# A change to a kernel

A Trainium2 kernel in raw Bass. Each change is traced through the code before it is run; then its result is given, and at the end why.

## The inputs

From the reference program:

~~~python
D_MODEL = 1024
BATCH = 1
SEQ = 1024
DEPTH = 1
EXPAND = 2
D_INNER = EXPAND * D_MODEL
D_CONV = D_INNER // 2
D_RET = D_INNER - D_CONV
RET_HEADS = 4
RET_QK_DIM = 256
RET_V_DIM = D_RET // RET_HEADS
CONV_WIDTH = 31
CHUNK = 128
ROPE_BASE = 10000.0
NORM_EPS = 1e-6
N_IN = 3 * D_CONV + 2 * RET_HEADS * RET_QK_DIM + 2 * D_RET
_first_inputs = first_inputs
_narrow_inputs = first_inputs
CHUNK_2 = 64
D_MIX = D_MODEL
HEAD_DIM = 64
GROUP_W = D_MIX // 4
A_GROUPS = GROUP_W // HEAD_DIM
A_BLOCK = 128
B_HEADS = GROUP_W // HEAD_DIM
B_PREV_CHUNKS = 8
B_BAND = (B_PREV_CHUNKS + 1) * CHUNK_2
REL_CLIP = 128
C_HEADS = GROUP_W // HEAD_DIM
IDX_HEADS = 8
IDX_DIM = 64
TOPK_MAX = 256
Q_BLOCK = 128
T5_BUCKETS = 32
T5_MAX_DIST = 128
N_MEM = 256
M_HEADS = GROUP_W // HEAD_DIM
DEEPNORM_ALPHA = (2 * DEPTH) ** 0.25
DEEPNORM_BETA = (8 * DEPTH) ** -0.25
LN_EPS = 1e-5
D_IN = sum(SPLITS)
_first_inputs_2 = second_inputs
_narrow_inputs_2 = second_inputs
CHUNK_3 = 64
D_FF = 2816
def setup_inputs(seed=0):
    out = dict(first_inputs(seed))
    for name, value in second_inputs(seed + 1).items():
        if name != "x":
            out[name + "_2"] = value
    for name, value in third_inputs(seed + 2).items():
        if name != "x":
            out[name + "_3"] = value
    return out
def setup_inputs(seed=0):
    import zlib
    import numpy as np
    out = dict(_drawn_inputs(seed))
    spreads = {}
    factors = {}
    for name, (base, spread) in spreads.items():
        noise = np.random.default_rng([zlib.crc32(name.encode()), seed]).standard_normal(out[name].shape)
        drawn = base * np.exp(spread * noise) if base else spread * noise
        out[name] = __import__('jax').numpy.asarray(drawn.astype(out[name].dtype))
    for name, factor in factors.items():
        out[name] = (out[name] * factor).astype(out[name].dtype)
    return out
~~~

## The kernel

This version passes the check below. Parts that the changes do not touch are left out, as marked.

~~~python
from contextlib import ExitStack
import numpy as np
import concourse.bass as bass
from concourse import mybir
F32 = mybir.dt.float32
F32R = mybir.dt.float32r
I32 = mybir.dt.int32
ACT = mybir.ActivationFunctionType
ALU = mybir.AluOpType
AXX = mybir.AxisListType.X
P = 128
S = 1024
D = 1024
KT = D // P
TT = S // P
# ... lines 16 to 56 left out
def build(nc, a, out):
# ... lines 58 to 70 left out
    with top:
# ... lines 72 to 969 left out
        ch_hi, ch_lo, ch_mm, ch_out, h2_lo_ok = (sem(x) for x in ("ch_hi", "ch_lo", "ch_mm", "ch_out", "h2_lo_ok"))
# ... lines 971 to 1194 left out
                    center(j, t)
                    if j == 1:
                        out_lows(dve, at0 + 7)
                dve.wait_ge(sd_ok, g + 1)
                nc.vector.reciprocal(rv1, sd2).then_inc(rv_ok, 1)
                dve.wait_ge(rv_ok, g + 1)
                for j, t in enumerate(tokens):
                    finish(j, t)
                    out_lows(dve, at0 + 8 + j)
            for t in O_GROUPS[-1]:
                low_part(t)
        row2 = at(148, "row2", [P, TT, N_R2])
        kmT = at(172.25, "kmT", [P, 2, MEM])
        vm = at(174.25, "vm", [P, 2, MEM])
        b_row = at(16, "b_row", [1, N_R2])
        tie = at(16, "tie", [P, S])
        counted = at(13, "counted", [P, 2, S], mybir.dt.uint8)
        iws = at(205, "iws", [P, TT, 8])
        small3 = at(205.25, "small3", [P, 80])
        top_i = at(15.5, "top_i", [P, 3, 6], I32)
        top_f = at(15.625, "top_f", [P, 2, 6])
        def chan(name, i=0):
            return T2[name][0] + i
        def chan_at(o):
            if chan("iq") <= o < chan("mq"):
                return 84 + 4 * (o - chan("iq"))
            return 100 if o == chan("ik") else 20 + 4 * (o - chan("mq")) if o >= chan("mq") else 84 + 4 * o
        chT = [at(chan_at(o), f"ch{o}", [P, S]) for o in range(25)]
        relu = at(104, "relu", [P, 2, S])
        mem_sb = at(84, "mem_sb", [P, 2, D])
        memT = at(92, "memT", [P, KT, MEM])
        w_km = at(100, "w_km", [P, 2, D])
        w_vm = at(108, "w_vm", [P, KT, MEM])
        NR0 = 384
        def row_buffers(n):
            width = N_R2 - NR0 if n else NR0
            return (at(116 + KT * width / 256, f"row_hi{n}", [P, KT, width], F32R),
                    at(116, f"row_raw{n}", [P, KT, width]), at(116, f"row_lo{n}", [P, KT, width], F32R))
        w_row = [row_buffers(n) for n in range(2)]
        SC_AT = {t: sum((u + 1) * P for u in range(2, t)) for t in range(2, TT)}
        choice = at(184.5, "choice", [P, sum((u + 1) * P for u in range(2, TT))])
        ch_raw = [wt[:, 0, :, :], wt[:, 1, :, :], at(201, "ch_raw", [P, KT, P])[:]]
        ch_part_lo = [at(kb, f"ch_lo{i}", [P, KT, P], F32R) for i, kb in enumerate((5, 9, 201))]
        ch_part_hi = [at(kb, f"ch_hi{i}", [P, KT, P], F32R) for i, kb in enumerate((177, 104, 108, 176.5, 180.5))]
        mem_in, kv_mm, kv_ok, memT_mm, memT_ok = (sem("mem_in"), sem("kv_mm"), sem("kv_ok"), sem("memT_mm"),
                                                  sem("memT_ok"))
        b_in, wr_in, row_hi, row_lo, row_mm, row_ok, bq_ok, iws_ok = (sem(x) for x in (
            "b_in", "wr_in", "row_hi", "row_lo", "row_mm", "row_ok", "bq_ok", "iws_ok"))
        lg_mm, relu_ok, acc_ok = sem("lg_mm"), sem("relu_ok"), sem("acc_ok")
        corner_set, counts_ok, step_ok, cand_ok, thr_ok, tie_step = (sem("top_" + x) for x in (
            "corner", "counts", "step", "cand", "thr", "tie"))
        QB = [chan("bq"), chan("bq", 1), chan("cq"), chan("cq", 1), chan("mq"), chan("mq", 1)] + \
            [chan("iq", i) for i in range(4)]
        logits = [(t, g) for t in range(2, TT) for g in range(8)]
        groups = [("iq", 4, ACT.Identity, 0.125), ("ik", 1, ACT.Identity, 1.0), ("cg", 2, ACT.Silu, 1.0),
                  ("a_u", 2, ACT.Gelu_apprx_tanh, 1.0), ("a_g", 2, ACT.Silu, 1.0), ("bq", 2, ACT.Identity, 0.125),
# ... lines 1251 to 1256 stand in the diff
        mixedT = at(52, "mixedT", [P, KT, S])
        wsT = at(136, "wsT", [P, HEADS, P])
        a_row = at(138, "a_row", [1, HEADS * P])
        a_g_bc = at(132, "a_g_bc", [P, MEM])
        a_b_bc = at(133, "a_b_bc", [P, MEM])
        a_in, a_gelu, a_sd, a_mv, a_v_ok, a_mm, a_own, ws_ok, a_mul, a_mixed = (sem(x) for x in (
            "a_in", "a_gelu", "a_sd", "a_mv", "a_v_ok", "a_mm", "a_own", "ws_ok", "a_mul", "a_mixed"))
        st6a = small3[:, 0:48].rearrange("p (t s) -> p t s", s=6)
        mva = small3[:, 48:64].rearrange("p (t s) -> p t s", s=2)
        sda, rva = small3[:, 64:72], small3[:, 72:80]
        def ch_hi_of(n):
            return ch_part_hi[n if n < 3 else 3 if n % 2 == 0 else 4]
        def channel_weights(sp, n):
            if n >= 3:
                sp.wait_ge(ch_mm, n - 2)
            sp.dma_start(ch_raw[n % 3], a["w_ch2"][channels[n][0], :, :].rearrange("p (k c) -> p k c", k=KT))\
                .then_inc(ch_w[n % 3], 16)
        def channel_high(act, n):
            act.wait_ge(ch_w[n % 3], 16 * (n // 3 + 1))
            if n >= 3:
                act.wait_ge(ch_mm, max(1, n - 1))
            nc.scalar.activation(ch_hi_of(n)[:], ch_raw[n % 3], ACT.Copy).then_inc(ch_hi, 1)
        def channel_step(pe, n, i):
            h, k = divmod(i, KT)
            if i == 0:
                pe.wait_ge(ch_lo, n + 1)
                used = [m for m in range(n) if CH_PAIR[m] == CH_PAIR[n]]
                if used:
                    pe.wait_ge(ch_out, used[-1] + 1)
            last = products(pair[CH_PAIR[n]][:, h, :], [ch_hi_of(n)[:, k, :], ch_part_lo[n % 3][:, k, :]],
                            [x[:, k, h * HALF:(h + 1) * HALF] for x in h2_parts], k, KT)
            if i == 2 * KT - 1:
                last.then_inc(ch_mm, 1)
        def channel(pe, n, h):
            for k in range(KT):
                channel_step(pe, n, h * KT + k)
        def mix_sync(sp):
            for n in range(3, 8):
                channel_weights(sp, n)
            sp.wait_ge(row_mm, TT)
            sp.dma_start(w_row[0][1][:], a["w_row2"][:, :, 0:NR0]).then_inc(wr_in, 16)
            channel_weights(sp, 8)
            channel_weights(sp, 9)
            sp.wait_ge(relu_ok, len(logits))
            sp.wait_ge(acc_ok, len(logits))
            sp.dma_start(mem_sb[:], a["mem"].rearrange("(m p) d -> p m d", p=P)).then_inc(mem_in, 16)
            sp.dma_start(w_km[:], a["w_km"].rearrange("o p k -> p o k")).then_inc(mem_in, 16)
            sp.dma_start(w_vm[:], a["w_vm"]).then_inc(mem_in, 16)
            sp.wait_ge(row_mm, 2 * TT)
            sp.dma_start(a_g_bc[:], bcast(a["a_ln_g"], 0, MEM)).then_inc(a_in, 16)
            sp.dma_start(a_b_bc[:], bcast(a["a_ln_b"], 0, MEM)).then_inc(a_in, 16)
            sp.dma_start(wsT[:], a["a_wsT"]).then_inc(a_in, 16)
            sp.dma_start(a_row[:], a["a_bs"]).then_inc(a_in, 16)
            for n in range(10, N_CH):
                channel_weights(sp, n)
        def mix_gpsimd(pool):
            for n in range(N_CH):
                pool.wait_ge(ch_hi, n + 1)
                nc.gpsimd.tensor_tensor(ch_part_lo[n % 3][:], ch_raw[n % 3], ch_hi_of(n)[:].bitcast(F32),
                                        ALU.subtract).then_inc(ch_lo, 1)
            pool.wait_ge(ch_mm, N_CH)
            for c in range(2):
                pool.wait_ge(a_mul, c + 1)
                nc.gpsimd.tensor_tensor(mixedT[:, c, :], chT[chan("a_u", c)][:], chT[chan("a_g", c)][:],
                                        ALU.mult).then_inc(a_mixed, 1)
        def row_bank(j):
            return pair[3 * (j % 4 // 2)][:, j % 2, :]
        def row_columns(n):
            return (NR0, N_R2) if n else (0, NR0)
        def mix_tensor(pe):
            def row_projection(step, n):
                c0, c1 = row_columns(n)
                pe.wait_ge(row_lo, step + 1)
                pe.wait_ge(b_in, 16)
                for t in range(TT):
                    j = step * TT + t
                    if t >= 4:
                        pe.wait_ge(row_ok, j - 3)
                    bank = row_bank(j)[:, 0:c1 - c0]
                    for k in range(KT):
                        products(bank, [x[:, k, t * P:(t + 1) * P] for x in h2_parts],
                                 [w_row[n][i][:, k, :] for i in (0, 2)], k, KT, last=False)
                    nc.tensor.matmul(bank, ones_row[:], b_row[:, c0:c1], start=False, stop=True).then_inc(row_mm, 1)
            for n in (3, 4):
                for h in range(2):
                    channel(pe, n, h)
            pe.wait_ge(ch_out, 3)
            row_projection(0, 1)
# ... lines 1345 to 1350 stand in the diff
                    pe.wait_ge(relu_ok, n - 1)
                for c0 in range(0, (t + 1) * P, HALF):
                    w = min(HALF, (t + 1) * P - c0)
                    for r in (0, 64):
                        last = nc.tensor.matmul(pair[(n + r // 64) % 3][:, c0 // HALF, 0:w],
                                                chT[chan("iq", g // 2)][r:r + 64, t * P:(t + 1) * P],
# ... lines 1357 to 1363 stand in the diff
            pe.wait_ge(ch_out, 7)
            row_projection(1, 0)
            pe.wait_ge(mem_in, 48)
            for m in range(2):
                for k in range(KT):
                    last = nc.tensor.transpose(pair[1 + m][:, k // 4, k % 4 * P:(k % 4 + 1) * P],
                                               mem_sb[:, m, k * P:(k + 1) * P], ident[:])
                last.then_inc(memT_mm, 1)
            pe.wait_ge(memT_ok, 2)
            for o in range(2):
                for k in range(KT):
                    last = nc.tensor.matmul(pair[1][:, o, 0:MEM], w_km[:, o, k * P:(k + 1) * P], memT[:, k, :],
                                            start=(k == 0), stop=(k == KT - 1))
                last.then_inc(kv_mm, 1)
            for m in range(2):
                for k in range(KT):
                    last = nc.tensor.matmul(pair[2][:, m, 0:MEM], memT[:, k, m * P:(m + 1) * P], w_vm[:, k, :],
                                            start=(k == 0), stop=(k == KT - 1))
                last.then_inc(kv_mm, 1)
            pe.wait_ge(row_ok, 2 * TT)
            for n in range(7, SGU_AT):
                if n == 9:
                    pe.wait_ge(kv_ok, 4)
                for h in range(2):
                    channel(pe, n, h)
            pe.wait_ge(ws_ok, 1)
            pe.wait_ge(ch_out, 18)
            for c in range(2):
                for half in range(2):
                    for i in range(2):
                        g = 2 * c + i
                        nc.tensor.matmul(pair[c][64 * i:64 * i + 64, half, :], ones_row[:, 0:64],
                                         a_row[:, g * P:(g + 1) * P].rearrange("p (o s) -> p o s", o=1).broadcast_to(
                                             [1, 4, P]), start=True, stop=False)
                for t in range(TT):
                    pe.wait_ge(a_v_ok, t + 1)
                    for i in range(2):
                        g = 2 * c + i
                        last = nc.tensor.matmul(pair[c][64 * i:64 * i + 64, t // 4, t % 4 * P:(t % 4 + 1) * P],
                                                row2[:, t, g * 64:(g + 1) * 64], wsT[:, g, :], start=False,
                                                stop=(t % 4 == 3))
                last.then_inc(a_mm, 1)
            for n in range(SGU_AT, N_CH):
                if n in (LATE, LATE + 1):
                    pe.wait_ge(a_mul, n - LATE + 1)
                for h in range(2):
                    channel(pe, n, h)
        def mix_scalar(act):
            def row_high(step, n):
                act.wait_ge(wr_in, 16 * (step + 1))
                nc.scalar.activation(w_row[n][0][:], w_row[n][1][:], ACT.Copy).then_inc(row_hi, 1)
            def evacuate(n):
                o, func, scale = channels[n]
                act.wait_ge(ch_mm, n + 1)
                nc.scalar.activation(chT[o][:], flat(pair[CH_PAIR[n]]), func, bias=col("b_in_2", o),
                                     scale=scale).then_inc(ch_out, 1)
            def row_evacuation(step, n):
                c0, c1 = row_columns(n)
                for t in range(TT):
                    j = step * TT + t
                    act.wait_ge(row_mm, j + 1)
                    nc.scalar.activation(row2[:, t, c0:c1], row_bank(j)[:, 0:c1 - c0], ACT.Copy).then_inc(row_ok, 1)
            act.wait_ge(h_ok, TT)
            row_high(0, 1)
            act.wait_ge(bq_ok, 1)
            for n in range(5):
                act.wait_ge(ch_mm, n + 1)
                if n == 0:
                    channel_high(act, 3)
                    channel_high(act, 4)
                if n >= 3:
                    channel_high(act, n + 2)
                evacuate(n)
            act.wait_ge(h2_out[0], 48)
            act.wait_ge(h2_out[1], 48)
            row_evacuation(0, 1)
            for n, (t, g) in enumerate(logits):
                act.wait_ge(lg_mm, n + 1)
                if n >= 2:
                    act.wait_ge(acc_ok, n - 1)
                w = (t + 1) * P
# ... lines 1445 to 1451 stand in the diff
            act.wait_ge(ch_mm, 7)
            channel_high(act, 8)
            evacuate(6)
            row_evacuation(1, 0)
            act.wait_ge(row_ok, 2 * TT)
            nc.scalar.activation(row2[:, :, 0:MEM], row2[:, :, 0:MEM], ACT.Gelu_apprx_tanh).then_inc(a_gelu, 1)
            for m in range(2):
                act.wait_ge(memT_mm, m + 1)
                nc.scalar.activation(memT[:, :, m * P:(m + 1) * P],
                                     flat(pair[1 + m]).rearrange("p (k s) -> p k s", s=P), ACT.Copy).then_inc(memT_ok, 1)
            for i in range(4):
                act.wait_ge(kv_mm, i + 1)
                nc.scalar.activation((kmT if i < 2 else vm)[:, i % 2, :], pair[1 + i // 2][:, i % 2, 0:MEM],
                                     ACT.Copy).then_inc(kv_ok, 1)
            for n in range(7, N_CH):
                act.wait_ge(ch_mm, n + 1)
                if n + 2 < N_CH:
                    channel_high(act, n + 2)
                if n < LATE:
                    evacuate(n)
                if n == 12:
                    act.wait_ge(a_mv, 1)
                    nc.scalar.activation(sda, mva[:, :, 1], ACT.Sqrt, bias=eps5[:]).then_inc(a_sd, 1)
            for n in range(LATE, N_CH):
                evacuate(n)
        def mix_vector(dve):
            chain = Count(dve, a_own)
            def row_low(step, n):
                dve.wait_ge(row_hi, step + 1)
                nc.vector.tensor_tensor(w_row[n][2][:], w_row[n][1][:], w_row[n][0][:].bitcast(F32),
                                        ALU.subtract).then_inc(row_lo, 1)
            def gate_statistics():
                dve.wait_ge(a_gelu, 1)
                for t in range(TT):
                    chain.mark(nc.vector.bn_stats(st6a[:, t, :], row2[:, t, 0:MEM]))
                chain.settle()
                for t in range(TT):
                    last = nc.vector.bn_aggr(mva[:, t, :], st6a[:, t, :])
                last.then_inc(a_mv, 1)
                dve.wait_ge(a_in, 64)
                nc.vector.memset(wsT[64:128, :, 0:64], 0.0).then_inc(ws_ok, 1)
                dve.wait_ge(a_mv, 1)
                for t in range(TT):
                    chain.mark(nc.vector.scalar_tensor_tensor(row2[:, t, 0:MEM], row2[:, t, 0:MEM], mva[:, t, 0:1],
                                                              a_g_bc[:], ALU.subtract, ALU.mult))
            def gate_norm():
                dve.wait_ge(a_sd, 1)
                chain.mark(nc.vector.reciprocal(rva, sda))
                chain.settle()
                for t in range(TT):
                    nc.vector.scalar_tensor_tensor(row2[:, t, 0:MEM], row2[:, t, 0:MEM], rva[:, t:t + 1], a_b_bc[:],
                                                   ALU.mult, ALU.add).then_inc(a_v_ok, 1)
            def gate_product(c):
                dve.wait_ge(a_mm, c + 1)
                dve.wait_ge(ch_out, 9)
                u = chT[chan("a_u", c)][:]
# ... lines 1508 to 1515 left out
                                        accum_out=found[:, t - 2:t - 1]).then_inc(counts_ok, 1)
            for n, o in enumerate(QB):
                last = nc.vector.tensor_scalar(col("b_in_2", o), col("b_in_2", o), 0.125, None, ALU.mult)
            last.then_inc(bq_ok, 1)
            row_low(0, 1)
            dve.wait_ge(row_ok, TT)
            nc.vector.tensor_scalar(iws[:], row2[:, :, R2["iw"][0]:N_R2], float(8 ** -0.5), None,
                                    ALU.mult).then_inc(iws_ok, 1)
            dve.wait_ge(iws_ok, 1)
            for n, (t, g) in enumerate(logits):
                w = (t + 1) * P
                sc = scores(t)
                dve.wait_ge(relu_ok, n + 1)
                if g == 0:
                    nc.vector.tensor_scalar(sc, relu[:, n % 2, 0:w], iws[:, t, g:g + 1], None,
                                            ALU.mult).then_inc(acc_ok, 1)
                else:
                    dve.wait_ge(acc_ok, n)
                    nc.vector.scalar_tensor_tensor(sc, relu[:, n % 2, 0:w], iws[:, t, g:g + 1], sc, ALU.mult,
                                                   ALU.add).then_inc(acc_ok, 1)
                if n == 18:
                    row_low(1, 0)
            dve.wait_ge(acc_ok, len(logits))
            for t in range(2, TT):
                last = nc.vector.memset(choice[0:64, SC_AT[t] + t * P + 64:SC_AT[t] + (t + 1) * P], 0.98 * LOWEST)
            last.then_inc(corner_set, 1)
            dve.wait_ge(corner_set, 1)
            found, room = top_f[:, 0, :], top_f[:, 1, :]
            thr, cand, step = top_i[:, 0, :], top_i[:, 1, :], top_i[:, 2, :]
            for t in range(2, TT):
                count(0, t, 0.0, ALU.is_ge)
            dve.wait_ge(counts_ok, 6)
            nc.vector.tensor_scalar(thr, found, TOPK - 0.5, 1.0, ALU.is_ge, ALU.subtract).then_inc(thr_ok, 1)
            dve.wait_ge(thr_ok, 1)
            nc.vector.tensor_scalar(cand, thr, 1 << 30, None, ALU.bitwise_xor).then_inc(cand_ok, 1)
            for n in range(31):
                bit = 30 - n
                dve.wait_ge(cand_ok, n + 1)
                for t in range(2, TT):
                    count(n + 1, t, cand[:, t - 2:t - 1].bitcast(F32), ALU.is_ge)
                dve.wait_ge(counts_ok, 6 * (n + 2))
                nc.vector.tensor_scalar(step, found, TOPK - 0.5, float(1 << bit), ALU.is_ge, ALU.mult).then_inc(step_ok, 1)
                dve.wait_ge(step_ok, n + 1)
                dve.wait_ge(thr_ok, n + 1)
                if bit:
                    nc.vector.scalar_tensor_tensor(cand, thr, 1 << (bit - 1), step, ALU.bitwise_xor,
                                                   ALU.bitwise_xor).then_inc(cand_ok, 1)
                nc.vector.tensor_tensor(thr, thr, step, ALU.bitwise_xor).then_inc(thr_ok, 1)
                if n == 8:
                    gate_statistics()
                if n == 12:
                    gate_norm()
                if n in (26, 28):
                    gate_product((n - 26) // 2)
            dve.wait_ge(thr_ok, 32)
            for t in range(2, TT):
# ... lines 1572 to 1577 stand in the diff
            least, room = top_i[:, 0, t - 2:t - 1].bitcast(F32), top_f[:, 1, t - 2:t - 1]
            dve.wait_ge(tie_step, n + 1)
            if i == 0:
                nc.vector.tensor_scalar(x, sc, least, None, ALU.is_equal).then_inc(tie_step, 1)
            elif i == 1:
                nc.vector.tensor_tensor_scan(out=x, data0=ones_col[:].broadcast_to([P, (t + 1) * P]), data1=x, initial=0.0,
                                             op0=ALU.mult, op1=ALU.add).then_inc(tie_step, 1)
            elif i == 2:
                nc.vector.tensor_scalar(x, x, room, None, ALU.is_le).then_inc(tie_step, 1)
            elif i == 3:
                nc.vector.scalar_tensor_tensor(x, sc, least, x, ALU.is_ge, ALU.mult).then_inc(tie_step, 1)
            elif i == 4:
                nc.vector.scalar_tensor_tensor(sc, sc, least, x, ALU.is_gt, ALU.max).then_inc(tie_step, 1)
            else:
                nc.vector.tensor_scalar(sc, sc, 1.0, -NEG, ALU.subtract, ALU.mult).then_inc(tie_step, 1)
        bias_b = [at(201, "bias_b0", [P, 2, BAND]), at(46, "bias_b1", [P, 2, BAND])]
        t5 = at(84, "t5", [P, HEADS, S])
        w_o2 = at(116, "w_o2", [P, KT, D])
        small_x = at(177, "small_x", [P, 32])
        nmax, sums, mx, rsum = small_x[:, 0:4], small_x[:, 4:12], small_x[:, 12:16], small_x[:, 16:24]
        sums_rep = at(178, "sums_rep", [P, 2, 2, 64])
        gated_rep = at(179, "gated_rep", [P, 2, P])
        def chan_keys(name):
            return lambda h: chT[chan(name, h // 2)][64 * (h % 2):64 * (h % 2) + 64, :]
        def row_values(name):
            at0 = R2[name][0]
            return lambda kt, h: row2[:, kt, at0 + h * 64:at0 + (h + 1) * 64]
        s_x, pt_x = at(36, "s_x", [P, 4, BAND]), at(5, "pt_x", [P, 4, BAND])
        s_c, pt_c = at(100, "s_c", [P, 4, S]), at(20, "pt_c", [P, 4, S])
        group_m = {"q": chan("mq"), "gate": chan("mg"), "out": 6, "span": lambda t: (0, 2), "bias": None, "mask": None,
                   "keys": lambda h: kmT[64 * (h % 2):64 * (h % 2) + 64, h // 2, :],
                   "v": lambda kt, h: vm[:, kt, h * 64:(h + 1) * 64], "s": s_x, "pt": pt_x}
        group_b = {"q": chan("bq"), "gate": chan("bg"), "out": 2, "span": lambda t: (max(0, t - 4), min(t + 1, 5)),
                   "bias": lambda h, t, w: bias_b[h // 2][:, h % 2, BAND - w:BAND], "mask": lambda t: None,
                   "keys": chan_keys("bk"), "v": row_values("bv"), "s": s_x, "pt": pt_x}
        group_c = {"q": chan("cq"), "gate": chan("cg"), "out": 4, "span": lambda t: (0, t + 1),
                   "bias": lambda h, t, w: t5[:, h, S - w:S],
                   "mask": lambda t: choice[:, SC_AT[t]:SC_AT[t] + (t + 1) * P] if t >= 2 else None,
                   "keys": chan_keys("ck"), "v": row_values("cv"), "s": s_c, "pt": pt_c}
        at_items = [(g, t, p) for g in (group_m, group_b, group_c) for t in range(TT) for p in range(2)]
        N_ITEMS, FIRST_B, FIRST_C = len(at_items), 2 * TT, 4 * TT
        def width(n):
            return at_items[n][0]["span"](at_items[n][1])[1] * P
        units = []
        last_unit = []
        for n in range(N_ITEMS):
            tiles = width(n) // P
            for hh in range(2):
                units += [(n, hh, k0, min(4, tiles - k0)) for k0 in range(0, tiles, 4)]
            last_unit.append(len(units))
        units_of = [[u for u in range(len(units)) if units[u][0] == n] for n in range(N_ITEMS)]
        t_bank = [pair[2][:, 0, :], pair[2][:, 1, :]]
        biased = [0]
        for n in range(N_ITEMS):
            biased.append(biased[-1] + (2 if at_items[n][0]["bias"] else 0))
        at_bias = [sem(f"at_bias{i}") for i in range(2)]
        at_c, atsc_mm, drained, maxed, sc_max, ex_ok = (sem("at_" + x) for x in (
            "t5", "sc", "drained", "maxed", "max", "exp"))
        attr_mm, pt_ok, pv_mm, inv_sums, rs_ok, rep_ok, mixed_ok, corner_ok = (sem("at_" + x) for x in (
            "tr", "pt", "pv", "inv", "rs", "rep", "mixed", "corner"))
        wo2_early = sem("wo2_early")
        def o_slot(m):
# ... lines 1640 to 1646 stand in the diff
            return (n % 2,)
        def free_when(n):
            users = [m for m in range(n) if set(score_banks(m)) & set(score_banks(n))]
            return users[-1] if users else None
        def score_view(n, hh):
            b = score_banks(n)
            return flat(pair[hh])[:, b[0] * HALF:b[0] * HALF + width(n)]
        def attend_sync(sp):
            sp.wait_ge(ch_mm, N_CH)
            sp.dma_start(bias_b[1][:], a["bias_b"][:, 2:4, :]).then_inc(at_bias[1], 16)
            sp.dma_start(bias_b[0][:], a["bias_b"][:, 0:2, :]).then_inc(at_bias[0], 16)
            sp.wait_ge(a_mixed, 2)
            sp.dma_start(t5[:], a["bias_c"]).then_inc(at_c, 16)
            sp.wait_ge(mixed_ok, FIRST_C)
            for k in range(2):
                sp.dma_start(w_o2[:, k, :], a["w_out2"][:, k, :]).then_inc(wo2_early, 16)
        def attend_tensor(pe):
            def scores(n):
                g, t, p = at_items[n]
                first, _ = g["span"](t)
                before = free_when(n)
                if before is not None:
                    if at_items[before][0]["bias"]:
                        pe.wait_ge(drained, biased[before + 1])
                    else:
                        pe.wait_ge(ex_ok, 2 * before + 2)
                for c0 in range(0, width(n), HALF):
                    w = min(HALF, width(n) - c0)
                    for hh in range(2):
                        r = 64 * hh
                        last = nc.tensor.matmul(pair[hh][:, score_banks(n)[c0 // HALF], 0:w],
                                                chT[g["q"] + p][r:r + 64, t * P:(t + 1) * P],
                                                g["keys"](2 * p + hh)[:, first * P + c0:first * P + c0 + w],
                                                start=True, stop=True)
                        if c0 + w == width(n):
                            last.then_inc(atsc_mm, 1)
            def transposes(n):
                for u in units_of[n]:
                    _, hh, k0, count = units[u]
                    pe.wait_ge(ex_ok, 2 * n + hh + 1)
                    if u >= 2:
                        pe.wait_ge(pt_ok, u - 1)
                    for k in range(count):
                        last = nc.tensor.transpose(t_bank[u % 2][:, k * P:(k + 1) * P],
                                                   at_items[n][0]["s"][:, n % 2 * 2 + hh, (k0 + k) * P:(k0 + k + 1) * P],
                                                   ident[:])
                    last.then_inc(attr_mm, 1)
            def values(n):
                g, t, p = at_items[n]
                first, tiles = g["span"](t)
                pe.wait_ge(pt_ok, last_unit[n])
                if n >= 2:
                    pe.wait_ge(mixed_ok, n - 1)
                for k in range(tiles):
                    for hh in range(2):
                        last = nc.tensor.matmul(o_slot(n)[64 * hh:64 * hh + 64, :], g["v"](first + k, 2 * p + hh),
                                                g["pt"][:, n % 2 * 2 + hh, k * P:(k + 1) * P],
                                                start=(k == 0), stop=(k == tiles - 1))
# ... lines 1705 to 1714 stand in the diff
                    values(n - 2)
        def attend_scalar(act):
            def exponent(n, hh):
                g, t, p = at_items[n]
                s_ = g["s"][:, n % 2 * 2 + hh, 0:width(n)]
                act.wait_ge(sc_max, 2 * n + hh + 1)
                if g["bias"] is None and n >= 2:
                    act.wait_ge(attr_mm, last_unit[n - 2])
                nc.scalar.activation(s_, s_ if g["bias"] else score_view(n, hh), ACT.Exp,
                                     bias=nmax[:, n % 2 * 2 + hh:n % 2 * 2 + hh + 1],
                                     accum_out=sums[:, n % 4 * 2 + hh:n % 4 * 2 + hh + 1]).then_inc(ex_ok, 1)
            def copies(n, hh):
                for u in units_of[n]:
                    _, h_, k0, count = units[u]
                    if h_ != hh:
                        continue
                    act.wait_ge(attr_mm, u + 1)
                    if n >= 2:
                        act.wait_ge(pv_mm, n - 1)
                    nc.scalar.activation(at_items[n][0]["pt"][:, n % 2 * 2 + hh, k0 * P:(k0 + count) * P],
                                         t_bank[u % 2][:, 0:count * P], ACT.Copy).then_inc(pt_ok, 1)
            for n in range(N_ITEMS + 1):
                for hh in range(2):
                    if n >= 1:
                        copies(n - 1, hh)
                    if n < N_ITEMS:
                        exponent(n, hh)
        def attend_vector(dve):
            def maxima(n, hh):
                g, t, p = at_items[n]
                w, i = width(n), n % 2 * 2 + hh
                s_, p_, m_ = g["s"][:, i, 0:w], score_view(n, hh), mx[:, i:i + 1]
                dve.wait_ge(atsc_mm, 2 * n + hh + 1)
# ... lines 1748 to 1754 stand in the diff
                    bias, mask = g["bias"](2 * p + hh, t, w), g["mask"](t)
# ... lines 1756 to 1762 stand in the diff
                        dve.wait_ge(drained, biased[n] + hh + 1)
# ... lines 1764 to 1771 stand in the diff
                    dve.wait_ge(pv_mm, n - 1)
                at0 = n % 4 * 2
                nc.vector.reciprocal(rsum[:, at0:at0 + 2], sums[:, at0:at0 + 2]).then_inc(inv_sums, 1)
                dve.wait_ge(inv_sums, n + 1)
                nc.vector.tensor_copy(sums_rep[:, n % 2, :, :], rsum[:, at0:at0 + 2].rearrange(
                    "p (h o) -> p h o", o=1).broadcast_to([P, 2, 64])).then_inc(rs_ok, 1)
            def mix(n):
                g, t, p = at_items[n]
                tok = slice(t * P, (t + 1) * P)
                dve.wait_ge(pv_mm, n + 1)
                nc.vector.tensor_tensor(gated_rep[:, n % 2, :], rep_slot(n), chT[g["gate"] + p][:, tok],
                                        ALU.mult).then_inc(rep_ok, 1)
                dve.wait_ge(rep_ok, n + 1)
                nc.vector.tensor_tensor(mixedT[:, g["out"] + p, tok], o_slot(n), gated_rep[:, n % 2, :],
                                        ALU.mult).then_inc(mixed_ok, 1)
            for n in range(N_ITEMS + 3):
                if n == FIRST_B:
                    for i, b in enumerate(bias_b):
                        dve.wait_ge(at_bias[i], 16)
                        nc.vector.memset(b[0:64, :, BAND - 64:BAND], NEG)
                        nc.vector.memset(b[64:128, :, 0:64], NEG).then_inc(corner_ok, 1)
                    dve.wait_ge(corner_ok, 2)
                if n == FIRST_C:
                    dve.wait_ge(at_c, 16)
                    nc.vector.memset(t5[0:64, :, S - 64:S], NEG).then_inc(corner_ok, 1)
                    dve.wait_ge(corner_ok, 3)
                if n < N_ITEMS:
                    maxima(n, 0)
                if 0 <= n - 1 < N_ITEMS:
                    reciprocals(n - 1)
                if n < N_ITEMS:
# ... lines 1803 to 1810 stand in the diff
                first_sync(sp)
                ret_sync(sp)
                out_sync(sp)
                mix_sync(sp)
                attend_sync(sp)
            @block.tensor
            def _(pe):
                first_tensor(pe)
                ret_tensor(pe)
                out_tensor(pe)
                mix_tensor(pe)
                attend_tensor(pe)
            @block.scalar
            def _(act):
                first_scalar(act)
                ret_scalar(act)
                out_scalar(act)
                mix_scalar(act)
                attend_scalar(act)
            @block.vector
            def _(dve):
                first_vector(dve)
                ret_vector(dve)
                out_vector(dve)
                mix_vector(dve)
                attend_vector(dve)
            @block.gpsimd
            def _(pool):
                ret_gpsimd(pool)
                mix_gpsimd(pool)
        clear_semaphores(keep=(wo2_early,))
        h3T = (at(84, "h3_hi", [P, KT, S], F32R), at(174, "h3_lo", [P, KT, S], F32R))
        p3_w = [sem(f"p3_w{s}") for s in range(2)]
        def w_i(n):
            return a["w_i3"][:, n, :]
        h3 = nc.dram_tensor("h3", (S, D), F32, kind="Internal").ap()
        ALPHA = float(2.0 ** 0.25)
        project_out("out2", lambda k, t: mixedT[:, k, t * P:(t + 1) * P], lambda k: w_o2[:, k, :],
                    [0, 1, 6, 7, 2, 3, 4, 5],
                    [(w_o2[:, k:k + 2, :], a["w_out2"][:, k:k + 2, :], n) for n, k in ((2, 6), (4, 2), (6, 4))], h2,
                    at(152, "xt2", [P, 2, D]), None, at(160, "small4", [P, 32]), at(161, "lg2", [P, D]),
                    at(165, "lb2", [P, D]), a["ln_g2"], a["ln_b2"], h3, hT=h3T, alpha=ALPHA,
                    bias=(at(169, "bo2", [P, D]), a["b_out2"]),
                    prefetch=lambda sp: load_rows(sp, w_i, 0, 2, p3_w, None), early=(wo2_early, 32),
                    split={"raw": mixedT, "x": (h3T[0], at(52, "mixed_lo", [P, KT, S], F32R)),
                           "w": (at(16, "w_o2_hi", [P, KT, D], F32R), at(116, "w_o2_lo", [P, KT, D], F32R))})
        clear_semaphores(keep=p3_w)
        p3 = at(16, "p3", [P, 2 * KT, S])
        masks = at(80, "masks", [P, LEVELS + 1, P], I32)
        vi = at(116, "vi", [P, TT, HALF])
        p3_parts = (at(156.5, "p3_hi", [P, 2, KT, P], F32R), at(164.5, "p3_lo", [P, 2, KT, P], F32R))
        win = [at(148 + 4.125 * i, f"win{i}", [P, S + 16]) for i in range(2)]
        pool_inv = at(15, "pool_inv", [P, 4, 16])
        pool_w = at(13, "pool_w", [P, 4, P])
        lbs = at(4.25, "lbs", [P, 8, 4])
        p3_mm, p3_out, p3_hi, p3_split, i_mm, i_out = sem("p3_mm"), sem("p3_out"), sem("p3_hi_ok"), sem("p3_split"), sem("i_mm"), sem("i_out")
        c3_in, win_step, lb_dve, lb_act = sem("c3_in"), sem("win_step"), sem("lb_dve"), sem("lb_act")
        with nc.Block() as block:
# ... lines 1869 to 1902 left out
            def _(dve):
# ... lines 1904 to 1917 left out
                for g, w in enumerate(POOL_WINDOWS):
# ... lines 1919 to 1922 left out
                    while m < w:
# ... lines 1924 to 1941 left out
        def upto(n, which):
            return sum(which(kind) for _, kind in items[:n + 1])
# ... lines 1944 to 1983 left out
        with nc.Block() as block:
            @block.vector
            def _(dve):
                def merge(n):
# ... lines 1988 to 1994 left out
                    m_ = masks[:, lev:lev + 1, :].broadcast_to([P, TT, P])
                    nc.vector.copy_predicated(score[:, h, :].rearrange("p (c s) -> p c s", s=P), m_,
# ... lines 1997 to 2406 left out
def layout(x):
    w1, w2, w3 = x["w_in"][0], x["w_in_2"][0], x["w_in_3"][0]
    b2 = x["b_in_2"][0]
    cut = np.cumsum([0, 256, 256, 256, 256, 256, 256, 256, 256, 256, 256, 256, 512, 64, 8, 256, 256])
    seg = dict(zip("a_u a_v a_g bq bk bv bg cq ck cv cg iq ik iw mq mg".split(), zip(cut[:-1], cut[1:])))
    def pick(m, names):
        return np.concatenate([m[..., seg[n][0]:seg[n][1]] for n in names], axis=-1)
# ... lines 2414 to 2431 left out
    sent = {
        "cols": np.concatenate([packed[n] for n, _ in COLUMNS], axis=1),
# ... lines 2434 to 2462 left out
~~~

## The check

Each version is built for the chip and then run in the instruction-level simulator with its race detector on. The run must end, and the outputs must be finite and agree with the reference within bounds. A version can fail by a data race, a semaphore race, a deadlock, NaN or inf, wrong values, a read of memory that it has not written, or a refusal by the build. The simulator fills memory that was never written with NaN and refuses most reads of bytes that still belong to an earlier tile.

## Change 1, to the kernel above

~~~diff
--- before.py
+++ after.py
@@ -1251,6 +1251,7 @@
                   ("bk", 2, ACT.Identity, 1.0), ("bg", 2, ACT.Silu, 1.0), ("cq", 2, ACT.Identity, 0.125),
                   ("ck", 2, ACT.Identity, 1.0), ("mq", 2, ACT.Identity, 0.125), ("mg", 2, ACT.Silu, 1.0)]
         channels = [(chan(name, i), func, scale) for name, count, func, scale in groups for i in range(count)]
+        N_TIES, TIES_AHEAD = 6 * (TT - 2), 24
         N_CH, LATE, FILL = len(channels), 21, (5, 6)
         SGU_AT = 19
         CH_PAIR = [2, 0, 3, 1, 2, 3, 3] + [n % 4 for n in range(7, SGU_AT)] + [2, 3, 0, 1, 2, 3]
@@ -1345,6 +1346,7 @@
             pe.wait_ge(ch_out, 5)
             pe.wait_ge(row_ok, TT)
             at_fill = 0
+            logit_cols = [sum(logits[m][0] - 1 for m in range(0, n + 1, 2)) for n in range(0, len(logits), 2)]
             for n in range(0, len(logits), 2):
                 t, g = logits[n]
                 if n >= 2:
@@ -1357,7 +1359,7 @@
                                                 chT[chan("ik")][r:r + 64, c0:c0 + w], start=True, stop=True)
                         if c0 + w == (t + 1) * P:
                             last.then_inc(lg_mm, 1)
-                while at_fill < (n + 2) * 4 * KT // len(logits):
+                while at_fill < 4 * KT * logit_cols[n // 2] // logit_cols[-1]:
                     channel_step(pe, FILL[at_fill // (2 * KT)], at_fill % (2 * KT))
                     at_fill += 1
             pe.wait_ge(relu_ok, len(logits))
@@ -1445,7 +1447,7 @@
                 nc.scalar.activation(relu[:, n % 2, 0:w], flat(pair[n % 3])[:, 0:w], ACT.Relu).then_inc(relu_ok, 1)
                 if n == 16:
                     row_high(1, 0)
-                if n == 24:
+                if n == 35:
                     act.wait_ge(ch_mm, 6)
                     channel_high(act, 7)
                     evacuate(5)
@@ -1572,6 +1574,8 @@
                 count(32, t, thr[:, t - 2:t - 1].bitcast(F32), ALU.is_gt)
             dve.wait_ge(counts_ok, 6 * 33)
             nc.vector.tensor_scalar(room, found, -1.0, float(TOPK), ALU.mult, ALU.add).then_inc(tie_step, 1)
+            for n in range(TIES_AHEAD):
+                tie_operation(dve, n)
         def tie_operation(dve, n):
             t, i = 2 + n // 6, n % 6
             sc, x = choice[:, SC_AT[t]:SC_AT[t] + (t + 1) * P], tie[:, 0:(t + 1) * P]
@@ -1640,7 +1644,6 @@
             return pair[3][:, m % 2, 0:P]
         def rep_slot(m):
             return pair[3][:, m % 2, P:2 * P]
-        N_TIES = 6 * (TT - 2)
         def score_banks(n):
             if width(n) > HALF:
                 return (0, 1)
@@ -1705,10 +1708,12 @@
                 pe.wait_ge(rs_ok, n + 1)
                 nc.tensor.transpose(rep_slot(n), sums_rep[:, n % 2, :, :].rearrange("p h d -> p (h d)"),
                                     ident[:]).then_inc(pv_mm, 1)
-            pe.wait_ge(ch_out, N_CH)
+            pe.wait_ge(ch_out, N_CH - 2)
             for n in range(N_ITEMS + 2):
                 if n < N_ITEMS:
                     scores(n)
+                if n == 0:
+                    pe.wait_ge(ch_out, N_CH)
                 if 0 <= n - 1 < N_ITEMS:
                     transposes(n - 1)
                 if n >= 2:
@@ -1748,7 +1753,7 @@
                 if n >= 2:
                     dve.wait_ge(ex_ok, 2 * (n - 2) + hh + 1)
                 if g["bias"] is None:
-                    nc.vector.reduce_max(m_, p_, AXX).then_inc(maxed, 1)
+                    nc.vector.tensor_reduce(nmax[:, i:i + 1], p_, op=ALU.max, axis=AXX, negate=True).then_inc(sc_max, 1)
                 else:
                     if n >= 2:
                         dve.wait_ge(attr_mm, last_unit[n - 2])
@@ -1756,7 +1761,7 @@
                     if mask is None:
                         nc.vector.tensor_tensor_reduce(out=s_, in0=p_, in1=bias, scale=1.0, scalar=LOWEST,
                                                        op0=ALU.add, op1=ALU.max, accum_out=m_).then_inc(maxed, 1)
-                        dve.wait_ge(maxed, 2 * n + hh + 1)
+                        dve.wait_ge(maxed, biased[n] + hh + 1)
                         dve.sem_inc(drained, 1)
                     else:
                         nc.vector.tensor_tensor(s_, p_, bias, ALU.add).then_inc(drained, 1)
@@ -1764,8 +1769,8 @@
                         dve.wait_ge(tie_step, 1 + 6 * (t - 1))
                         nc.vector.tensor_tensor_reduce(out=s_, in0=s_, in1=mask, scale=1.0, scalar=LOWEST,
                                                        op0=ALU.add, op1=ALU.max, accum_out=m_).then_inc(maxed, 1)
-                dve.wait_ge(maxed, 2 * n + hh + 1)
-                nc.vector.tensor_scalar(nmax[:, i:i + 1], m_, -1.0, None, ALU.mult).then_inc(sc_max, 1)
+                    dve.wait_ge(maxed, biased[n] + hh + 1)
+                    nc.vector.tensor_scalar(nmax[:, i:i + 1], m_, -1.0, None, ALU.mult).then_inc(sc_max, 1)
             def reciprocals(n):
                 dve.wait_ge(ex_ok, 2 * n + 2)
                 if n >= 2:
@@ -1803,8 +1808,8 @@
                     maxima(n, 1)
                 if n >= 3:
                     mix(n - 3)
-                if n < N_TIES:
-                    tie_operation(dve, n)
+                if TIES_AHEAD + n < N_TIES:
+                    tie_operation(dve, TIES_AHEAD + n)
         with nc.Block() as block:
             @block.sync
             def _(sp):
~~~

### Trace

1. The diff, hunk by hunk:
 - `N_TIES, TIES_AHEAD = 6 * (TT - 2), 24` moves a constant up and adds one.
 - `logit_cols` is a new list of running column sums, 24 entries, one per pair of logits.
 - The fill loop on TensorE now paces `channel_step` for channels 5 and 6 (`FILL`) by `logit_cols`. It touches `pair[3]`, `ch_mm`, `ch_lo` and `ch_out`.
 - On ScalarE the block with `channel_high(act, 7)` and `evacuate(5)` moves from n == 24 to n == 35. It touches `ch_mm`, `ch_hi` and `ch_out`.
 - VectorE runs `tie_operation` 0 to 23 at the end of `mix_vector` (`choice`, `tie`, `tie_step`).
 - The old `N_TIES` line goes.
 - `attend_tensor` first waits for `ch_out` N_CH - 2, then for N_CH after `scores(0)`.
 - `maxima` without bias writes `nmax` directly with a negated reduction. `maxed` now counts biased items only.
 - The remaining ties run as `TIES_AHEAD + n`.

2. `logit_cols` by hand. `logits` holds (t, g) for t in 2..7 and 8 values of g, so 48 entries, and four even indices m per t. Each adds `logits[m][0] - 1`, from 1 for t = 2 to 6 for t = 7. After t = 2 the sum is 4, then 12, 24 and 40, and for t = 6 it goes 45, 50, 55, 60; t = 7 ends at 84. `logit_cols[-1]` is 84 and `4 * KT` is 32.

3. Fill limits, `32 * logit_cols[n // 2] // 84`:
 - n = 0: 32 // 84 = 0, no step.
 - n = 2: 64 // 84 = 0.
 - n = 14 (sum 12): 384 // 84 = 4.
 - n = 22 (sum 24): 768 // 84 = 9.
 - n = 30 (sum 40): 1280 // 84 = 15.
 - n = 32 (sum 45): 1440 // 84 = 17.
 - n = 46: 32.
 All 32 steps are issued by the end, so the total agrees with two channels of 16 steps. The indices into `FILL` stay at 0 and 1.

4. What the steps of n = 32 contain. At entry `at_fill` is 15. Step 15 is `channel_step(pe, 5, 15)`, which is i = 2 * KT - 1 and raises `ch_mm` to 6. Step 16 is `channel_step(pe, 6, 0)`. With i == 0 it runs `pe.wait_ge(ch_lo, n + 1)`, meaning 7, and then the wait on `ch_out` for the earlier users of the pair.

5. Is `ch_lo` 7 reachable? ScalarE issued `channel_high(act, n + 2)` for n = 3 and 4, that is channels 5 and 6, before the logits began. GpSimd's loop then subtracts for channel 6 once `ch_hi` is 7. That wait is met without help from the moved block.

6. Which `ch_out` value is required? `CH_PAIR` begins 2, 0, 3, 1, 2, 3, 3, so channel 6 uses pair 3, and `used` is [2, 5]. The wait is `pe.wait_ge(ch_out, 6)`. The printed increments of `ch_out` come from `evacuate`. The first ScalarE loop evacuates channels 0 to 4, giving 5. The sixth is `evacuate(5)`, inside the moved `if n == 35:`.

7. When does ScalarE reach `evacuate(5)`? Its logit loop starts each trip with `act.wait_ge(lg_mm, n + 1)`. For n = 34 it needs 35 and for n = 35 it needs 36. TensorE increments `lg_mm` twice per pair, once for r = 0 and once for r = 64, on the last column block. After the products of pair n = 32 the count is 34. Values 35 and 36 come from the pair n = 34, which TensorE's stream places after the fill loop of n = 32.

8. Could TensorE pass the wait and issue pair 34 anyway? `pe.wait_ge` is an instruction in TensorE's own stream. The Trainium skill, in its TensorE page, says matmuls start and complete in program order and that only weight loads are pulled ahead; that covers no skip over a semaphore wait. The `lg_mm` increments are attached to matmuls behind it. So TensorE holds at `ch_out` 6, ScalarE holds at `lg_mm` 35 in trip n = 34, and the cycle is closed: `ch_out` 6 needs trip 35, trip 35 needs `lg_mm` 36, and `lg_mm` 36 needs `ch_out` 6.

9. Check the same counting on the earlier version, to see whether the method is sound. The old limit was `(n + 2) * 32 // 48`. At n = 22 it was 16, completing channel 5, and at n = 24 it was 17, issuing the first step of channel 6. `lg_mm` stood at 26 then, so ScalarE could run trip 24 (needs 25), take `ch_mm` 6 and evacuate channel 5. That closed. The new pairing puts the need at pair 32, served with `lg_mm` 34, while the supply sits at trip 35. The distance of two trips is the failure.

10. Can another engine release it? VectorE's accumulation at index 34 waits for `relu_ok` 35, which ScalarE has not issued. GpSimd waits for `ch_hi` 8, which is `channel_high(act, 7)` in the same moved block. Sync waits on `relu_ok` or `ch_mm` further on. No engine other than ScalarE increments `ch_out` in the printed lines.

11. Ties ahead. `tie_operation(dve, n)` waits for `tie_step` n + 1; the `room` instruction gives 1 and each operation adds one, so 24 operations leave 25. The later loop covers n = 24..35. The mask wait for t = 7 asks 1 + 36 = 37, the final value. `tie` at 16 KiB has a 4 KiB extent, so it ends at 20. `tie_operation` is defined after `mix_vector` but is called at block build time, where the name exists.

12. Early scores. Evacuations 21 and 22 use `CH_PAIR` 0 and 1, and 23 and 24 use 2 and 3, as the list ends 2, 3, 0, 1, 2, 3 from 19 on and there are 25 channels. `scores(0)` writes pairs 0 and 1, and `ch_out` 23 has released those. It reads `mq` chunks; in channel order `mq` is 21, 22 and `mg` 23, 24, so the operands are written too. `kmT` was evacuated earlier.

13. The maxima. Items without bias leave `maxed` alone, and biased items wait for `biased[n] + hh + 1`, which matches two per biased item. `tensor_reduce` with a PSUM input and an SBUF output is a VectorE operation on one tensor. `sc_max` still rises once per half. Nothing here fails before the hold of step 8.

14. Forecast. The hold in steps 6 to 8 does not depend on timing: TensorE stops in the fill of pair 32 on every schedule, before any attention item begins. The later hunks close. The version is expected to stop in a deadlock.

Verdict before the run: it deadlocks (chance of passing: 2 in 100).

### Result

The version deadlocked.

~~~text
DeadlockException: Deadlock detected!
simulate(): machine quiescent with 54 timeline(s) still parked — deadlock:
  core 0 I-11987: parked on SemWait { wait: SyncWait { sync_type: semaphore, id: 207, ant_name: Some("relu_ok"), wait_mode: sem_ge_imm, wait_value: Some(35), wait_reg: None }, receive_overhead_ns: 11 }
  core 0 I-13879: parked on SemWait { wait: SyncWait { sync_type: semaphore, id: 158, ant_name: Some("ch_hi"), wait_mode: sem_ge_imm, wait_value: Some(8), wait_reg: None }, receive_overhead_ns: 35 }
  core 0 I-6117: parked on SemWait { wait: SyncWait { sync_type: semaphore, id: 161, ant_name: Some("ch_out"), wait_mode: sem_ge_imm, wait_value: Some(6), wait_reg: None }, receive_overhead_ns: 29 }
[cut]
~~~

## Trying a fix

Steps 6 to 8 found this. The message's `ch_out` 6 is TensorE before channel 6; `relu_ok` 35 is VectorE and `ch_hi` 8 is GpSimd, both as step 10 has them. ScalarE's `lg_mm` line falls in the cut part. `evacuate(5)` must come by trip 33, which `lg_mm` 34 permits.

~~~diff
--- before.py
+++ after.py
@@ -1448,5 +1448,5 @@
                 if n == 16:
                     row_high(1, 0)
-                if n == 35:
+                if n == 33:
                     act.wait_ge(ch_mm, 6)
                     channel_high(act, 7)
~~~

Trip 33 needs `lg_mm` 34, which pair 32 supplies before its fill; step 15 then gives `ch_mm` 6 with no need of `ch_out` 6. ScalarE can evacuate channel 5 and TensorE goes on to channel 6. Pair 32 itself asks only `relu_ok` 31. The later hunks, above all the early scores, the negated reduction and the ties ahead, have not yet run past the hold. Their counts and extents close on paper, so a hidden second fault is the main risk. Chance of passing: 90 in 100.

The patched version passed the check.

The pass confirms that `lg_mm` 34 carries ScalarE to `evacuate(5)` and that no later hunk fails this check; the patched version was not run on a chip, and no hunk was tested alone. The patch cures the fault, adds no wait and gives up only the choice of trip 35. That ScalarE is parked at `lg_mm` 35 is read from the code, since the printed part of the message does not show its line. "must come by trip 33" holds for the fill limits as they stand: delaying step 16 to pair 34 would, by the code, also serve.

## Why change 1 failed

The deciding rule comes from the code: a queue stopped at a wait cannot issue the increment behind it. Before the change, evacuation trip 24 needed a count of 25, and pair 24 had raised it to 26 before its fill. A chip would hang too, since the semaphore waits are in the program; the Trainium skill's page on debugging hangs names an unsatisfiable set of waits as a usual cause.

The trace in hindsight. The forecast was right, and by the real cause; steps 6 to 8 decided it and hold. The recount of the sums (4, 12, 24, 40, 60, 84), of the old limits 16 at n = 22 and 17 at n = 24, and of the tie count 37 agrees. The pass of the patched version, whose one edit moves only the block that holds `channel_high(act, 7)` and `evacuate(5)`, bears out for this check steps 11 to 13 on ties, early scores and maxima.

To carry over. When interleaved work is repaced on one queue, recompute at which trip its first blocking wait is issued, and compare it with the trip at which the other queue can supply the value, using the semaphore counts reached by then.
